# A change to a kernel

A Trainium2 kernel in raw Bass. Each change is traced through the code before it is run; then its result is given, and at the end why.

## The inputs

From the reference program:

~~~python
D_MODEL = 1024
BATCH = 1
SEQ = 512
DEPTH = 1
HEAD_DIM = 64
DIL_GROUPS = ((128, 1), (512, 4), (2048, 16))
DIL_HEADS_PER_GROUP = 4
N_DIL_HEADS = DIL_HEADS_PER_GROUP * len(DIL_GROUPS)
N_SB_HEADS = 8
DIL_WIDTH = N_DIL_HEADS * HEAD_DIM
DIL_OUT_WIDTH = DIL_HEADS_PER_GROUP * HEAD_DIM
SB_WIDTH = N_SB_HEADS * HEAD_DIM
D_FF = 4 * D_MODEL
BLOCK = 128
RMS_EPS = 1e-6
NEG_INF = -1e30
IN_COLS = 3 * DIL_WIDTH + 3 * SB_WIDTH + 2 * D_MODEL
SPLITS = (DIL_WIDTH, 2 * DIL_WIDTH, 3 * DIL_WIDTH,
          3 * DIL_WIDTH + SB_WIDTH, 3 * DIL_WIDTH + 2 * SB_WIDTH, 3 * DIL_WIDTH + 3 * SB_WIDTH,
          3 * DIL_WIDTH + 3 * SB_WIDTH + D_MODEL)
CHUNK = 64
N_META = 16
EPS = 1e-6
POOL_WIDTH = 512
POOL_GROUPS = 4
POOL_GROUP_DIM = POOL_WIDTH // POOL_GROUPS
POOL_WINDOWS = (2, 4, 8, 16)
GLA_HEADS = 4
GLA_DK = 64
GLA_DV = 128
GLA_KEY = GLA_HEADS * GLA_DK
GLA_VAL = GLA_HEADS * GLA_DV
GLA_GATE_RANK = 16
GLA_TAU = 16.0
D_FF_2 = 4 * D_MODEL
def setup_inputs(seed=0):
    out = dict(first_inputs(seed))
    for name, value in second_inputs(seed + 1).items():
        if name != "x":
            out[name + "_2"] = value
    return out
def setup_inputs(seed=0):
    import zlib
    import numpy as np
    out = dict(_drawn_inputs(seed))
    spreads = {}
    factors = {'norm_mix_g': 4.122,
     'b_gate': 8.0,
     'b_gate_2': 3.797,
     'gla_norm_2': 4.107,
     'norm_mlp_g': 4.287}
    for name, (base, spread) in spreads.items():
        noise = np.random.default_rng([zlib.crc32(name.encode()), seed]).standard_normal(out[name].shape)
        drawn = base * np.exp(spread * noise) if base else spread * noise
        out[name] = __import__('jax').numpy.asarray(drawn.astype(out[name].dtype))
    for name, factor in factors.items():
        out[name] = (out[name] * factor).astype(out[name].dtype)
    return out
~~~

## The kernel

This version passes the check below. Parts that the changes do not touch are left out, as marked.

~~~python
from contextlib import ExitStack
import concourse.bass as bass
from concourse import mybir
F32 = mybir.dt.float32
F32R = mybir.dt.float32r
I32 = mybir.dt.int32
BF16 = mybir.dt.bfloat16
U32 = mybir.dt.uint32
ALU = mybir.AluOpType
ACT = mybir.ActivationFunctionType
AX_X = mybir.AxisListType.X
P = 128
DM = 1024
# ... lines 14 to 17 left out
ONE, ALL, REAL = 1, 2, 3
HALF2 = S2 // 2
DH = 64
# ... lines 21 to 25 left out
HB = 256
# ... lines 27 to 31 left out
CH, NCH = 64, 9
PADL = NCH * CH
# ... lines 34 to 36 left out
LEVELS = (64, 32, 16, 8, 4, 2)
# ... lines 38 to 47 left out
T2_MLP = T2_OUT + 8
T_END = T2_MLP + 16 * CHUNKS
N_MIX, N_MERGE, N_MLP, N_HID = 0, 8, 16, 24
N2_MIX = N_HID + 8
N2_POOL, N2_PM, N2_O, N2_M, N2_FFN = N2_MIX + 8, N2_MIX + 12, N2_MIX + 16, N2_MIX + 20, N2_MIX + 28
N2_HID = N2_FFN + 8
def staged(n):
    return n + 1 - sum(KT for n0 in (N_MIX, N_MLP, N2_MIX, N2_FFN) if n0 < n)
def make_loads():
    loads, t = [], 0
    def add(name, at, kt, slabs):
        nonlocal t
        loads.append((name, at, kt, slabs, t))
        t += slabs
    def wide(name, base, tiles, kt=KT):
        n = 2 * KT // kt
        for i in range(0, tiles, n):
            add(name, base + i * P, kt, n)
    wide("w_in", 0, 18)
    wide("w_in", 3 * DIL_W + 3 * SB_W, 8)
    wide("w_in", 3 * DIL_W, 12)
    wide("w_in", 3 * DIL_W + 3 * SB_W + DM, 8)
    wide("w_up_dil", 0, 8, 2)
    wide("w_up_sb", 0, 8, 4)
    wide("w_out", 0, 8)
    assert t == T_MLP
    first_mlp = len(loads)
    for c in range(CHUNKS):
        wide("mlp_in", c * DM, 8)
        for i in range(4):
            add("mlp_out", (c, i), KT, 2)
    assert t == T2
    wide("w_in_2", 768, 2)
    add("w_in_2", 2048, KT, 1)
    wide("w_in_2", 512, 2)
    wide("w_in_2", 0, 4)
    wide("w_in_2", 1024, 4)
    wide("w_in_2", 1536, 4)
    add("pool_mix", 0, 4, 1)
    for i in range(0, 8, 2):
        add("w_in_2", 2064 + i * P, KT, 2)
        add("pool_out", i * P, 4, 2)
    wide("w_in_2", 2064 + DM, 8)
    wide("gla_out", 0, 8, 4)
    wide("w_out_2", 0, 8)
    assert t == T2_MLP
    second_mlp = len(loads)
    for c in range(CHUNKS):
        wide("mlp_in_2", c * DM, 8)
        for i in range(4):
            add("mlp_out_2", (c, i), KT, 2)
    return loads, first_mlp, second_mlp
def make_between():
    between = {t: [] for t in range(T2, T2_MLP)}
    between[T2_LR + 1] += [("gate_up",)]
    between[T2_LR + 2] += [("decay",)]
# ... lines 104 to 110 stand in the diff
            between[t] += [("unit_d", y)]
# ... lines 112 to 118 stand in the diff
    assert t <= T2_GY + 8
    between[T2_GY + 7] += [("kv", 0)]
    between[T2_GY + 8] += [("kv", 1)]
    for j in range(2):
        t = T2_GY + 11 + 4 * j
        between[t] += [("o_mm", j)]
        between[t + 1] += [("o_sq", j)]
        between[t + 2] += [("o_scale", j)]
        between[t + 3] += [("o_norm", 2 * j)]
        between[t + 5] += [("o_norm", 2 * j + 1)]
    return between
def build(nc, d):
    loads, first_mlp, second_mlp = make_loads()
    between = make_between()
    slab = {}
    for p, (_, _, kt, n, t) in enumerate(loads):
        for i in range(n):
            slab[t + i] = (p, i, kt, n)
    def weight_view(name, at, kt, cols):
        if name == "pool_mix":
            return d["w_pool_mix_2"][0].rearrange("g c e -> c g e")
        if name in ("mlp_out", "mlp_out_2"):
            c, i = at
            w = d["w_mlp_out" if name == "mlp_out" else "w_ff2_2"][0]
            return w[c * DM:(c + 1) * DM, i * 256:(i + 1) * 256].rearrange("(k p) n -> p k n", p=P)
        w = d[{"w_in": "w_in", "w_up_dil": "w_up_dil", "w_up_sb": "w_up_sb", "w_out": "w_out",
               "mlp_in": "w_mlp_in", "w_in_2": "w_in_2", "pool_out": "w_pool_out_2",
               "gla_out": "w_gla_out_2", "w_out_2": "w_out_2", "mlp_in_2": "w_ff1_2"}[name]][0]
        return w[:, at:at + cols].rearrange("(k p) n -> p k n", p=P)
    ctx = ExitStack()
    with ctx:
        def sb(name, shape, dt=F32):
            return ctx.enter_context(nc.sbuf_tensor(name, shape, dt))
        def sem(name):
            return ctx.enter_context(nc.semaphore(name))
        X = sb("X", [P, KT, S2])
        AA, BB = sb("AA", [P, 2, KT, S2], F32R), sb("BB", [P, 2, KT, S2], F32R)
        Ah, Al, Bh, Bl = AA[:, 0], AA[:, 1], BB[:, 0], BB[:, 1]
        raw = sb("raw", [P, 2, 2 * DM])
        wh, wl = sb("wh", [P, 2, DM], F32R), sb("wl", [P, 2, DM], F32R)
        F = sb("F", [P, 2, S2])
        SQ = sb("SQ", [P, 2, META + S2])
        SS, RS = sb("SS", [P, S2]), sb("RS", [P, S2])
        RS1 = SS[:, 0:S1]
        ident, ones = sb("ident", [P, P]), sb("ones", [P, P], F32R)
        epsb = sb("epsb", [P, 1])
        vecT = sb("vecT", [P, NVEC])
        halfb = sb("halfb", [P, 16])
        wgu = sb("wgu", [32, 256])
        stat = sb("stat", [P, 5, 16])
        ebe = sb("ebe", [P, 2, NCH])
        masks = sb("masks", [P, 6, CH])
        identb, futureb = sb("identb", [P, P], BF16), sb("futureb", [P, P], BF16)
        AR = 19456
        with nc.sbuf_tensor("arena", [P, AR], F32) as arena:
            pass
# ... lines 175 to 184 left out
        ps = ctx.enter_context(nc.psum_tensor("ps", [P, 8, 512], F32))
# ... lines 186 to 221 left out
        Kn = region(3328, 2, CH * 8)
# ... lines 223 to 225 left out
        st = region(4480, 2, 8 * P)
        On, osq = region(6528, 2, S1), region(3328, 8, P)
        sc = region(7552, 2, S1)
        Vn = region(8576, 5, 4 * P)
        Qs = region(11136, 2, S1)
# ... lines 231 to 295 left out
        d_ready, d_abs, d_exp, qk_ready, mm_done, sc_done = (
            sem("d_ready"), sem("d_abs"), sem("d_exp"), sem("qk_ready"), sem("mm_done"), sem("sc_done"))
        kn_psum, kn_copied, kv_psum, st_done = sem("kn_psum"), sem("kn_copied"), sem("kv_psum"), sem("st_done")
        o_step, o_sq, o_ms, o_sqrt, o_rstd, o_copied, o_turned = (
            sem("o_step"), sem("o_sq"), sem("o_ms"), sem("o_sqrt"), sem("o_rstd"), sem("o_copied"),
# ... lines 301 to 323 left out
        def parity_rows(r):
            return slice(CH - CH * r, 2 * CH - CH * r)
# ... lines 326 to 403 left out
        def class_order(k, dst, src):
            return (dst[:, k, 0:S1].rearrange("p (c i) -> p i c", c=4), src[:, k, 0:S1].rearrange("p (i c) -> p i c", c=4))
# ... lines 406 to 445 left out
        def level_ref(y):
            l, j = y // 2, y % 2
            c0 = 1 if l < len(LEVELS) else 0
            b = LEVELS[l] if l < len(LEVELS) else CH
            at = b // 2 - 1 if l < len(LEVELS) else CH - 1
            v = bS[:, j, c0 * CH:(c0 + 8) * CH].rearrange("p (a b) -> p a b", b=b)
            return v, v[:, :, at:at + 1].to_broadcast([P, S1 // b, b]), b
        U_DIAG, U_END, U_START = 2 * len(LEVELS), 2 * len(LEVELS) + 2, 2 * len(LEVELS) + 4
# ... lines 454 to 459 left out
        def _(sp):
# ... lines 461 to 482 left out
            def mlp_loads(which, w1, w2):
                t0, _, p0 = MLPS[which]
                with sp.Fori(0, CHUNKS - 1) as c:
                    for i in range(8):
                        sp.wait_ge(lo_ready, t0 + 16 * c + 2 * i - 2)
                        if i < 4:
                            src = w1[:, bass.ds(c * DM + i * 256, 256)]
                        else:
                            src = w2[bass.ds(c * DM, DM), (i - 4) * 256:(i - 3) * 256]
                        sp.dma_start(raw[:, (p0 + i) % 2, :].rearrange("p (k n) -> p k n", k=KT),
                                     src.rearrange("(k p) n -> p k n", p=P))\
# ... lines 494 to 537 left out
        def _(pool):
# ... lines 539 to 557 left out
            for c in range(4):
                rows = slice(32 * c, 32 * c + 32)
                pool.iota(DI0[rows, :], pattern=[[-1, 256]], base=P + c, channel_multiplier=4).then_inc(di_ready, 1)
                pool.wait_ge(di_ready, 2 * c + 1)
                pool.iota(DI4[rows, :], pattern=[[-1, 128]], base=96, channel_multiplier=1).then_inc(di_ready, 1)
# ... lines 563 to 599 left out
            def add_block(upper, left, accumulate, landed):
                for i in range(2):
                    src = mlp_block(upper, left)[i * HB:(i + 1) * HB, :].rearrange("(k p) n -> p k n", p=P)
                    if accumulate:
                        pool.dma_start(sum_half(i), src, accum_op=ALU.add).then_inc(landed, 16)
                    else:
                        pool.dma_start(sum_half(i), src).then_inc(landed, 16)
# ... lines 607 to 622 left out
            def s13_sums(which, c, q):
# ... lines 624 to 626 left out
                rows, cols = w[c * DM:(c + 1) * DM, :], slice(q * 256, (q + 1) * 256)
# ... lines 628 to 633 left out
                for o, s in ((0, S3), (1, S1_)):
                    at = slice(q * 256 + o * P, q * 256 + o * P + P)
                    pool.dma_start(blk(sums[:, s]), rows[0:S1, at].rearrange("(k p) n -> p k n", p=P))                        .then_inc(s13_base, 16)
                pool.wait_ge(s13_base, 32 * u + 32)
                for kappa, s in ((0, S3), (1, S1_)):
                    pool.dma_start(blk(sums[:, s]), rows[kappa * S1:(kappa + 1) * S1, right]
                                   .rearrange("(k p) n -> p k n", p=P), accum_op=ALU.add).then_inc(s13_sum[q % 2], 16)
            after(pool.memset(masks[:, :, :], 1.0))
            for i, b in enumerate((32, 16, 8, 4, 2, 1)):
                for h in range(2):
                    v = masks[64 * h:64 * h + 64, i, :].rearrange("p (a b) -> p a b", b=b)
                    after(pool.affine_select(out=v, in_=v, compare_op=ALU.is_ge, fill=0.0, base=0,
                                             pattern=[[-b, CH // b], [0, b]], channel_multiplier=1))
                    after(pool.affine_select(out=v, in_=v, compare_op=ALU.is_ge, fill=0.0, base=b - 1,
                                             pattern=[[b, CH // b], [0, b]], channel_multiplier=-1))
# ... lines 649 to 658 left out
            pool.memset(reset.rearrange("p (a b) -> p a b", b=CH)[:, :, 0:1], 0.0).then_inc(zeros2_ready, 1)
# ... lines 660 to 704 left out
        def _(act):
# ... lines 706 to 718 left out
            def split(n, dst, src):
                act.wait_ge(f_ready, staged(n))
                act.activation(dst, src, ACT.Copy).then_inc(hi_split, 1)
            def square(norm, m, kind):
# ... lines 723 to 725 left out
                src = X[:, m, S2 - width(kind):S2]
                act.activation(SQ[:, f % 2, 0:width(kind)], src, ACT.Square).then_inc(sq_ready, 1)
# ... lines 728 to 859 left out
            def block_high(hi, src, i):
                act.activation(two(hi, i), src, ACT.Copy).then_inc(tw_hi, 1)
            def mlp_tokens():
# ... lines 863 to 911 left out
                def square_out(src, col, n):
                    if n > 0:
                        act.wait_ge(y_sq, n)
                    act.activation(waste[:, 0:src.shape[1]], src, ACT.Square, scale=DM ** -0.5,
# ... lines 916 to 1062 left out
            act.preload_act_table(ACT.Sqrt)
            for m in range(KT):
                if m >= 1:
                    convert(T_OUT + m + 1)
                feed(1, N_MLP + m, m, G_MLP, ONE, Bh, lambda: act.wait_ge(evac_done, T_OUT + m + 1))
            convert(T_MLP + 1)
            stats(1)
            mlp(ONE)
            def decay_exp():
                act.preload_act_table_set(EXP_LN_SET)
                for j in range(2):
                    u, e = UU[:, j, :], E2
                    act.wait_ge(u_ready, 2)
                    if j == 1:
                        act.wait_ge(la_ready, 1)
                    act.activation(e, u, ACT.Abs).then_inc(u_abs, 1)
                    act.wait_ge(u_abs, j + 1)
                    act.activation(e, e, ACT.Exp, scale=-1.0).then_inc(u_exp, 1)
                    act.wait_ge(u_exp, j + 1)
                    act.activation(e, e, ACT.Ln, bias=1.0).then_inc(u_ln, 1)
                for j in range(2):
                    act.wait_ge(bs_ready, j + 1)
                    act.activation(ebe[:, j, :], bS[:, j, CH - 1:PADL:CH], ACT.Exp, scale=1.0 / TAU)\
                       .then_inc(ebe_ready, 1)
            def job(what):
                kind = what[0]
                if kind == "decay":
                    decay_exp()
                elif kind == "v_rows":
                    h = what[1]
                    act.wait_ge(vr_psum, h + 1)
                    act.activation(Vn[:, 0:4, h * P:(h + 1) * P],
                                   ps[:, 6 + h % 2, :].rearrange("p (m d) -> p m d", m=4), ACT.Copy)\
                       .then_inc(vr_copied, 1)
                    if h == 3:
                        act.wait_ge(vr_psum, 5)
                        act.activation(Vn[0:CH, 4, :], ps[0:CH, 6, :], ACT.Copy).then_inc(vr_copied, 1)
                elif kind == "unit_d":
                    y = what[1]
                    l, j = y // 2, y % 2
                    if l == U_DIAG // 2:
                        return
                    x = exp_no(y)
                    e = Ed[:, x % 2, :]
                    if y < U_START:
                        act.wait_ge(d_ready, x + 1)
                        act.activation(e, e, ACT.Abs).then_inc(d_abs, 1)
                        act.wait_ge(d_abs, x + 1)
                        act.activation(e, e, ACT.Exp, scale=-1.0 / TAU).then_inc(d_exp, 1)
                    else:
                        act.wait_ge(qk_ready, y - 2 + 1)
                        act.activation(e, bS[:, j, CH:], ACT.Exp, scale=1.0 / TAU).then_inc(d_exp, 1)
                elif kind == "unit_mm":
                    y = what[1]
                    if U_END <= y < U_START:
                        j = y - U_END
                        act.wait_ge(kn_psum, j + 1)
# ... lines 1120 to 1126 stand in the diff
                        hh, r, i = x // 4, x // 2 % 2, x % 2
                        act.activation(osq[:, x, :], ps[:, 4 + 2 * hh + r, i * P:(i + 1) * P], ACT.Square,
                                       accum_out=stat[:, 0, 8 * j + x:8 * j + x + 1]).then_inc(o_sq, 1)
                elif kind == "o_scale":
                    j = what[1]
                    act.wait_ge(o_ms, j + 1)
                    r = stat[:, 1, 8 * j:8 * j + 8]
                    act.activation(r, r, ACT.Sqrt).then_inc(o_sqrt, 1)
                elif kind == "o_norm":
                    h = what[1]
                    n = N2_O + h
                    split(n, Ah[:, h, 0:S1], F[:, n % 2, 0:S1])
                elif kind == "pool_split":
                    g = what[1]
                    n = N2_POOL + g
                    split(n, Ah[:, g, 0:S1], F[:, n % 2, 0:S1])
            def evac(t):
                if t == T2_PM:
                    for g in range(4):
                        n = N2_PM + g
                        split(n, Ah[:, 4 + g, 0:S1], F[:, n % 2, 0:S1])
                elif T2_R <= t < T2_PM:
                    i = t - T2_R
                    act.wait_ge(evac_done, t + 1)
                    if i >= 2:
                        act.wait_ge(silu_done, i - 1)
                    act.activation(G2[:, i % 2, :], sr[:, i, :], ACT.Tanh, scale=0.5).then_inc(silu_tanh, 1)
                elif T2_GY <= t < T2_GB and (t - T2_GY) % 4 < 2:
                    gate(t, G2[:, (t - T2_GY) % 2, :])
                elif T2_GB <= t < T2_GO:
                    gate(t, GB2[:, t - T2_GB, :])
                elif T2_GO <= t < T2_OUT:
                    n = N2_M + t - T2_GO
                    if t == T2_GO:
                        act.wait_ge(slab_done, T2_GO)
                    split(n, Bh[:, t - T2_GO, 0:S1], F[:, n % 2, 0:S1])
            for t in range(T2, T2_OUT):
                if t > T2:
                    convert(t + 1)
                if t == T2:
                    act.wait_ge(ms_ready, 2)
                    act.activation(RS[:, :], RS[:, :], ACT.Sqrt).then_inc(sqrt_ready, 1)
                    act.activation(RS1, RS1, ACT.Sqrt).then_inc(sqrt1_ready, 1)
                if t > T2:
                    evac(t - 1)
                if t == T2_GO:
                    act.preload_act_table(ACT.Sqrt)
                for what in between[t]:
                    job(what)
            evac(T2_OUT - 1)
            for m in range(KT):
                convert(T2_OUT + m + 1)
                feed(3, N2_FFN + m, m, G_FFN2, REAL, Ah, lambda: act.wait_ge(evac_done, T2_OUT + m + 1))
            convert(T2_MLP + 1)
            stats(3)
            mlp(REAL)
        @block.vector
        def _(dve):
# ... lines 1185 to 1195 left out
            def split(n, lo, src, hi):
                dve.wait_ge(hi_split, n + 1)
                dve.tensor_tensor(lo, src, hi, ALU.subtract).then_inc(act_ready, 1)
# ... lines 1199 to 1225 left out
            def scaled(t, dst, kind, rows=P):
                scale = RS[0:rows, META:S2] if kind == REAL else RS[0:rows, 0:width(kind)]
                dve.wait_ge(slab_done, t + 1)
                dve.tensor_tensor(tokens(dst, kind), dense_psum(t, kind)[0:rows], tokens(scale, kind), ALU.mult)\
# ... lines 1230 to 1424 left out
            def block_low(blocks, src, i, n):
                hi, lo = blocks
                dve.wait_ge(tw_hi, n)
                dve.tensor_tensor(two(lo, i), src, two(hi, i), ALU.subtract).then_inc(tw_lo, 1)
# ... lines 1429 to 1578 left out
            def qkv_a(t, src):
                i = t - T_QKV_A
                dst = qa[:, i, :] if i < 6 else ka[:, i - 6, :]
                if i < 6:
                    return by_block(dst), src.rearrange("p (n r c) -> p n r c", n=4, c=4)
                if i in (6, 7):
                    return dst, src
                return by_class(dst), src.rearrange("p (i c) -> p i c", c=4)
# ... lines 1587 to 1619 left out
            for t in range(T_QKV_A + 3, T_GATE_A + 1):
                if t - 1 < T_V_A:
                    dve.wait_ge(slab_done, t)
                    dst, src = qkv_a(t - 1, dense_psum(t - 1, ONE))
                    dve.tensor_tensor(dst, src, qkv_a(t - 1, RS[:, 0:S1])[1], ALU.mult).then_inc(evac_done, 1)
# ... lines 1625 to 1818 left out
                elif t < T2_OUT:
                    m = t - T2_GO
                    n = N2_M + m
                    f, g = F[:, n % 2, 0:S1], G2[:, m % 2, :]
                    gated(t, 24 + m, GB2[:, m, :], g, REAL)
                    dve.wait_ge(evac_done, t + 1)
                    if m >= 2:
                        dve.wait_ge(act_ready, n - 1)
                    dve.tensor_tensor(f, ma[:, m, :], g, ALU.add).then_inc(f_ready, 1)
            def job(what):
                kind = what[0]
                if kind == "gate_up":
                    for j in range(2):
                        dve.wait_ge(gu_psum, j + 1)
                        dve.tensor_scalar(tokens(UU[:, j, :], 2), ps[:, 4 + 2 * j:6 + 2 * j, 0:HALF2],
                                          vecT[:, B_GATE2 + j:B_GATE2 + j + 1], None, ALU.add).then_inc(u_ready, 1)
                elif kind == "decay":
                    for j in range(2):
                        dve.wait_ge(u_ln, j + 1)
                        dve.scalar_tensor_tensor(out=la[:, j, PAD:PADL], in0=UU[:, j, :], scalar=0.0, in1=E2,
                                                 op0=ALU.min, op1=ALU.subtract).then_inc(la_ready, 1)
                        dve.wait_ge(la_ready, j + 1)
                        dve.tensor_tensor_scan(bS[:, j, :], reset, la[:, j, :], 0.0, ALU.mult, ALU.add)\
                           .then_inc(bs_ready, 1)
                    dve.wait_ge(bs_ready, 2)
                elif kind == "unit_d":
                    y = what[1]
                    if y // 2 == U_DIAG // 2 or y >= U_START:
                        return
                    x = exp_no(y)
                    v, ref, b = level_ref(y)
                    if x >= 2:
                        dve.wait_ge(qk_ready, (y - 2 if y < U_DIAG else y - 4) + 1)
                    dve.tensor_tensor(Ed[:, x % 2, :].rearrange("p (a b) -> p a b", b=b), v, ref, ALU.subtract)\
                       .then_inc(d_ready, 1)
                elif kind == "unit_qk":
                    y = what[1]
                    l, j = y // 2, y % 2
                    if l == U_DIAG // 2:
                        dve.sem_inc(qk_ready, 1)
                        return
                    x = exp_no(y)
                    e = Ed[:, x % 2, :]
                    dve.wait_ge(d_exp, x + 1)
                    if y < U_DIAG:
                        if y >= 2:
                            dve.wait_ge(mm_done, y - 1)
                        dve.tensor_tensor(Qp[:, j, :], q2[:, j, :], e, ALU.mult)
                        dve.tensor_tensor(Kp[:, j, :], k2[:, j, CH:], e, ALU.mult).then_inc(qk_ready, 1)
                    elif y < U_START:
                        dve.wait_ge(mm_done, U_DIAG - 2 + j + 1)
                        dve.tensor_tensor(Kp[:, j, :], k2[:, j, 0:8 * CH], e, ALU.mult).then_inc(qk_ready, 1)
                    else:
                        dve.tensor_tensor(Qs[:, j, :], q2[:, j, :], e, ALU.mult).then_inc(qk_ready, 1)
                    dve.wait_ge(qk_ready, y + 1)
                elif kind == "unit_mm":
                    y = what[1]
# ... lines 1876 to 1883 stand in the diff
                    else:
                        dve.wait_ge(sc_done, y - 1)
                        dve.copy_predicated(
                            dst.rearrange("p h (a b) -> p h a b", b=CH),
                            masks[:, l - 1, :].bitcast(U32).unsqueeze(1).unsqueeze(1).to_broadcast([P, 2, 4, CH]),
                            src.rearrange("p h (a b) -> p h a b", b=CH)).then_inc(sc_done, 1)
                elif kind == "kv":
                    j = what[1]
                    dve.wait_ge(kv_psum, j + 1)
                    dve.wait_ge(ebe_ready, 2)
                    if j == 0:
                        dve.wait_ge(kn_psum, 2)
                    for c in range(8):
                        kv = ps[:, 4 + 2 * j + c % 2, c // 2 * P:(c // 2 + 1) * P]
                        dst = st[:, j, c * P:(c + 1) * P]
                        if c == 0:
                            ins = dve.tensor_copy(dst, kv)
                        else:
                            ins = dve.scalar_tensor_tensor(out=dst, in0=st[:, j, (c - 1) * P:c * P],
                                                           scalar=ebe[:, j, c:c + 1], in1=kv,
                                                           op0=ALU.mult, op1=ALU.add)
                        ins.then_inc(st_done, 1)
                        dve.wait_ge(st_done, 8 * j + c + 1)
                elif kind == "o_scale":
                    j = what[1]
                    r = stat[:, 1, 8 * j:8 * j + 8]
                    dve.wait_ge(o_sq, 8 * j + 8)
                    dve.tensor_scalar(r, stat[:, 0, 8 * j:8 * j + 8], 4.0 / P, 4.0 * EPS, ALU.mult, ALU.add)\
                       .then_inc(o_ms, 1)
                    dve.wait_ge(o_sqrt, j + 1)
                    dve.reciprocal(r, r).then_inc(o_rstd, 1)
                    dve.wait_ge(o_rstd, j + 1)
                    if j == 1:
                        dve.wait_ge(o_turned, 2)
                    for hh in range(2):
                        dve.tensor_tensor(On[:, hh, :].rearrange("p (r i d) -> p r i d", r=2, i=2),
                                          ps[:, 4 + 2 * hh:6 + 2 * hh, 0:2 * P].rearrange("p r (i d) -> p r i d", i=2),
                                          r[:, 4 * hh:4 * hh + 4].rearrange("p (r i) -> p r i", r=2).unsqueeze(3)
                                          .to_broadcast([P, 2, 2, P]), ALU.mult).then_inc(o_copied, 1)
                elif kind == "o_norm":
                    h = what[1]
                    dve.wait_ge(o_turned, h + 1)
                    n = N2_O + h
                    f = F[:, n % 2, 0:S1]
                    for q in range(2):
                        half = slice(q * 4 * CH, (q + 1) * 4 * CH)
                        ins = dve.scalar_tensor_tensor(
                            out=f[:, half].rearrange("p (e t) -> p e t", e=4),
                            in0=ps[:, 1 + 2 * (h % 2), :].rearrange("p (e q t) -> p q e t", e=4, q=2)[:, q],
                            scalar=vecT[:, GLA_G + h:GLA_G + h + 1],
                            in1=sr[:, h, half].rearrange("p (e t) -> p e t", e=4), op0=ALU.mult, op1=ALU.mult)
                    ins.then_inc(f_ready, 1)
                    split(n, Al[:, h, 0:S1], f, Ah[:, h, 0:S1])
                elif kind == "pool_split":
                    g = what[1]
                    w = WINDOWS[g]
                    n = N2_POOL + g
# ... lines 1941 to 1950 left out
            for t in range(T2, T2_OUT + 1):
# ... lines 1952 to 1966 left out
                if t < T2_OUT:
                    for what in between[t]:
# ... lines 1969 to 1980 left out
        def _(pe):
# ... lines 1982 to 2006 left out
            def value_unit(t, Oh, Ol):
# ... lines 2008 to 2010 left out
                for k in range(4):
                    for a in range(4):
                        of = slice(a * P, (a + 1) * P)
                        xh, xl = Oh[:, 4 * half + k, of], Ol[:, 4 * half + k, of]
                        for i, (x, w) in enumerate(((xh, h), (xh, l), (xl, h))):
                            mm = pe.matmul(ps[:, value_banks(t) + a // 2, a % 2 * 256:a % 2 * 256 + 256], x, w[:, k, :],
                                           start=(half == 0 and k == 0 and i == 0 and a % 2 == 0),
                                           stop=(half == 1 and k == 3 and i == 2), skip_group_check=True)
# ... lines 2019 to 2035 left out
            def strassen_chunk(which, c):
# ... lines 2037 to 2044 left out
                def block_product(a, b, bank, first, ready=None, ks=range(4)):
                    for k in ks:
                        if ready is not None:
                            ready(k)
                        for i, (w, x) in enumerate(((a[0], Hh), (a[0], Hl), (a[1], Hh))):
                            mm = pe.matmul(ps[:, bank, 0:HB], w[:, k, :], hidden_part(x, k, b),
                                           start=(first and k == 0 and i == 0), stop=(k == 3 and i == 2),
                                           skip_group_check=True)
# ... lines 2053 to 2097 left out
            def mlp_tokens():
# ... lines 2099 to 2102 left out
                def turn(bank, m0, token, first):
                    for m in range(4):
                        mm = pe.matmul(ps[:, bank, m * P:(m + 1) * P], X[:, m0 + m, META + token:META + token + P],
                                       ident[:, :], is_transpose=True, start=(first and m == 0), stop=False,
                                       skip_group_check=True)
                    return mm
                def token_product(w, b, banks, turned=None):
                    h, l = rows_of(w[0]), rows_of(w[1])
                    first = turned is None
                    for i, bank in enumerate(banks):
                        if turned is not None:
                            turn(bank, turned[0], turned[1] + i * P, False)
                        for k in range(4):
                            xh, xl = (hidden_part(x, k, b)[:, i * P:(i + 1) * P] for x in (Hh, Hl))
                            for n, (x, v) in enumerate(((xh, h), (xl, h), (xh, l))):
                                mm = pe.matmul(ps[:, bank, :], x, v[:, k, :], start=(first and k == 0 and n == 0),
                                               stop=(k == 3 and n == 2), skip_group_check=True)
# ... lines 2120 to 2253 left out
            def dil_scores(u):
# ... lines 2255 to 2257 left out
                for b in range(2):
                    rows = slice(DH * b, DH * b + DH)
                    pe.matmul(ps[:, 2 + b, 0:c1], qa[rows, jp, n * P:(n + 1) * P],
                              ka[rows, jp, (n + 1 - nb) * P:(n + 1) * P], start=True, stop=True)
                for g in (1, 2):
                    i, col = 2 * g + jp, c1 + (g - 1) * w
                    for c in range(4):
                        for b in range(2):
                            rows = slice(DH * b, DH * b + DH)
                            mm = pe.matmul(ps[32 * c:32 * c + 32, 2 + b, col:col + w],
                                           qa[rows, i, n * P + 32 * c:n * P + 32 * c + 32],
                                           ka[rows, i, c * P:c * P + w], start=True, stop=True)
# ... lines 2270 to 2289 left out
            def dil_pv(u):
# ... lines 2291 to 2297 left out
                for i in range(nb):
                    for b in range(2):
                        j = 2 * jp + b
                        pe.matmul(ps[DH * b:DH * b + DH, oa_bank(k), jp * P:(jp + 1) * P],
                                  Vna[:, n + 1 - nb + i, j * DH:(j + 1) * DH], PT[:, b, i * P:(i + 1) * P],
                                  start=(i == 0), stop=False, skip_group_check=True)
                if n < 2 and jp == 0:
                    pe.wait_ge(vs_landed, 64)
                for g in (1, 2):
                    for c in range(4):
                        for b in range(2):
                            j, at = 2 * jp + b, jp * P + 32 * c
                            if n < 2:
                                if g == 2:
                                    mm = pe.matmul(ps[DH * b:DH * b + DH, oa_bank(k), at:at + 32],
                                                   Vs[n][0:2 * w, c, j * DH:(j + 1) * DH],
                                                   PT[0:2 * w, b, c1 + 32 * c:c1 + 32 * c + 32],
                                                   start=False, stop=True, skip_group_check=True)
# ... lines 2316 to 2318 left out
                            mm = pe.matmul(ps[DH * b:DH * b + DH, oa_bank(k), at:at + 32],
                                           Vna[0:w, c, head * DH:(head + 1) * DH], PT[0:w, b, col:col + 32],
                                           start=False, stop=(g == 2), skip_group_check=True)
# ... lines 2322 to 2340 left out
            def sb_scores_mm(w):
# ... lines 2342 to 2346 left out
                for b in range(2):
                    rows = slice(DH * b, DH * b + DH)
                    pe.matmul(ps[:, 2 + b, 0:nk], qb[rows, hp, n * P:(n + 1) * P], kb[rows, hp, 0:nk],
# ... lines 2350 to 2365 left out
            def sb_pv_mm(w):
# ... lines 2367 to 2372 left out
                for i in range(n + 1):
                    for b in range(2):
                        h = 2 * hp + b
                        mm = pe.matmul(ps[DH * b:DH * b + DH, ob_bank(n), hp * P:(hp + 1) * P],
                                       Vnb[:, i, h * DH:(h + 1) * DH], PTb[:, b, i * P:(i + 1) * P],
                                       start=(i == 0), stop=(i == n), skip_group_check=True)
# ... lines 2379 to 2389 left out
                        pe.wait_ge(oa_ready, 4)
                    full_slab(T_UP_A + i - 16, Bh, Bl, 0, ONE)
                if 0 <= i - 2 < 16:
                    sb_turn(i - 2)
                if 0 <= i - 3 < 16:
                    sb_pv_mm(i - 3)
                if i < 16:
                    sb_scores_mm(i)
            for t in range(T_UP_A + SB_STEPS - 16, T_UP_B):
                full_slab(t, Bh, Bl, 0, ONE)
            pe.wait_ge(ob_ready, 4)
            for t in range(T_UP_B, T_OUT):
                full_slab(t, Bh, Bl, 2, ONE)
            for t in range(T_OUT, T_MLP):
                full_slab(t, Ah, Al, 0, ONE, split_ready(N_MERGE) if t == T_OUT else None)
            mlp(ONE)
            def first_stats():
                pe.wait_ge(meta_sums, 2)
                pe.wait_ge(first_lo, 1)
                pe.matmul(ps[:, 7, :], ones[:, :], first_sums_hi[:, 0], start=True, stop=False)
                pe.matmul(ps[:, 7, :], ones[:, :], first_sums_lo[:, 0], start=False, stop=True)
                pe.wait_ge(first_lo, 2)
                pe.matmul(ps[:, 6, :], ones[:, :], first_sums_hi[:, 1], start=True, stop=False)
                pe.matmul(ps[:, 6, :], ones[:, :], first_sums_lo[:, 1], start=False, stop=True)
                pe.matmul(ps[:, 5, 0:META], ones[:, :], meta_sums_hi, start=True, stop=False)
                pe.matmul(ps[:, 5, 0:META], ones[:, :], meta_sums_lo, start=False, stop=True).then_inc(stat_done, 1)
            pe.wait_ge(meta_split, 1)
            slab_with_stats(T2, (Bh, Bl), ALL, split_ready(N2_MIX), first_stats, 6)
            def job(what):
                kind = what[0]
                if kind == "gate_up":
                    pe.wait_ge(evac_done, T2_LR + 1)
                    pe.wait_ge(ms_ready, 2)
                    for j in range(2):
                        for half in range(2):
                            mm = pe.matmul(ps[:, 4 + 2 * j + half, 0:HALF2], wgu[:, j * P:(j + 1) * P],
                                           lr[0:32, half * HALF2:(half + 1) * HALF2], start=True, stop=True)
                        mm.then_inc(gu_psum, 1)
                elif kind == "v_rows":
                    h = what[1]
                    pe.wait_ge(evac_done, T2_V + h + 1)
                    if h >= 2:
                        pe.wait_ge(vr_copied, h - 1)
                    else:
                        pe.wait_ge(u_ready, 2)
                    for m in range(4):
                        mm = pe.transpose(ps[:, 6 + h % 2, m * P:(m + 1) * P], v2[:, h, m * P:(m + 1) * P], ident[:, :])
                    mm.then_inc(vr_psum, 1)
                    if h == 3:
                        pe.wait_ge(vr_copied, 3)
                        for g in range(4):
                            mm = pe.transpose(ps[0:CH, 6, g * P:(g + 1) * P], v2[:, g, 4 * P:PADL], ident[:, :])
                        mm.then_inc(vr_psum, 1)
                elif kind == "unit_mm":
                    y = what[1]
                    l, j = y // 2, y % 2
# ... lines 2446 to 2453 stand in the diff
                        for c in range(8):
# ... lines 2455 to 2461 stand in the diff
                    else:
                        for m in range(4):
                            mm = pe.transpose(ps[:, 6 + j, m * P:(m + 1) * P], Kp[:, j, m * P:(m + 1) * P], ident[:, :])
                        mm.then_inc(kn_psum, 1)
                elif kind == "kv":
                    j = what[1]
                    pe.wait_ge(kn_copied, 2)
                    pe.wait_ge(vr_copied, 5)
                    for c in range(8):
                        i, rows = c // 2, slice(CH * (c % 2), CH * (c % 2) + CH)
                        for hh in range(2):
                            b = 64 * hh
                            mm = pe.matmul(ps[b:b + 64, 4 + 2 * j + c % 2, i * P:(i + 1) * P],
                                           Kn[rows, j, i * P + b:i * P + b + 64],
                                           Vn[rows, i, (2 * j + hh) * P:(2 * j + hh + 1) * P], start=True, stop=True)
                    mm.then_inc(kv_psum, 1)
                elif kind == "o_mm":
                    j = what[1]
                    if j == 0:
                        pe.wait_ge(st_done, 16)
# ... lines 2482 to 2509 stand in the diff
                        pe.wait_ge(f_ready, staged(N2_O + 1))
                    for hh in range(2):
                        pe.wait_ge(o_copied, 2 * j + hh + 1)
                        for r in range(2):
                            for i in range(2):
                                e = 2 * i + r
                                mm = pe.transpose(ps[:, 1 + 2 * hh, e * P:(e + 1) * P],
                                                  On[:, hh, (2 * r + i) * P:(2 * r + i + 1) * P], ident[:, :])
                        mm.then_inc(o_turned, 1)
            for t in range(T2, T2_OUT):
                if t == T2_PM:
                    slab_start(t)
                    pe.wait_ge(vr_copied, 5)
                    h, l = w_slab(wh, t % 2, 4), w_slab(wl, t % 2, 4)
                    for g in range(4):
                        pe.wait_ge(act_ready, N2_POOL + g + 1)
                        for i, (a, b) in enumerate(((h, Ah), (h, Al), (l, Ah))):
                            mm = pe.matmul(pool_bank(g), a[:, g, :], b[:, g, 0:S1], start=(i == 0), stop=(i == 2))
                    mm.then_inc(slab_done, 1)
                elif T2_GY <= t < T2_GB and (t - T2_GY) % 4 >= 2:
                    full_slab(t, Ah, Al, 4, REAL, split_ready(N2_PM))
                elif T2_GO <= t:
                    full_slab(t, Ah, Al, 0, REAL, split_ready(N2_O))
                elif t == T2_LR:
                    slab_start(t)
                    for k in range(KT):
                        for b in (Bh, Bl):
                            for half in range(2):
                                mm = pe.matmul(dense_psum(t, ALL)[:, half, :], w_slab(wh, t % 2, KT)[:, k, :],
                                               b[:, k, half * HALF2:(half + 1) * HALF2],
                                               start=k == 0 and b is Bh, stop=k == KT - 1 and b is Bl)
                    mm.then_inc(slab_done, 1)
                elif t < T2_Q or T2_A <= t < T2_R:
                    if t > T2:
                        full_slab(t, Bh, Bl, 0, ALL)
                else:
                    full_slab(t, Bh, Bl, 0, REAL, None, META)
                for what in between[t]:
                    job(what)
            for t in range(T2_OUT, T2_MLP):
                full_slab(t, Bh, Bl, 0, REAL, split_ready(N2_M) if t == T2_OUT else None)
            mlp(REAL)
_INS = ["x", "norm_mix_g", "w_in", "b_gate", "w_up_dil", "w_up_sb", "w_out", "norm_mlp_g", "w_mlp_in",
        "w_mlp_out", "norm_final_g", "meta_tokens_2", "norm_mix_2", "w_in_2", "w_pool_mix_2", "pool_scale_2",
        "w_pool_out_2", "w_gate_up_2", "b_gate_2", "gla_norm_2", "w_gla_out_2", "w_out_2", "norm_ffn_2",
        "w_ff1_2", "w_ff2_2", "norm_final_2"]
def kernel(**inputs):
    import numpy as _np
    import concourse.bacc as _bacc
    from concourse.bass_utils import run_bass_kernel_spmd as _run
    nc = _bacc.Bacc("TRN2", target_bir_lowering=False, num_devices=1)
    arrays, aps = {}, {}
    for name in _INS:
        a = _np.ascontiguousarray(inputs[name])
        arrays[f"in_{name}"] = a
        aps[name] = nc.dram_tensor(f"in_{name}", a.shape, mybir.dt.from_np(a.dtype), kind="ExternalInput").ap()
# ... lines 2566 to 2569 left out
~~~

## The check

Each version is built for the chip and then run in the instruction-level simulator with its race detector on. The run must end, and the outputs must be finite and agree with the reference within bounds. A version can fail by a data race, a semaphore race, a deadlock, NaN or inf, wrong values, a read of memory that it has not written, or a refusal by the build. The simulator fills memory that was never written with NaN and refuses most reads of bytes that still belong to an earlier tile.

## Change 1, to the kernel above

~~~diff
--- before.py
+++ after.py
@@ -104,7 +104,7 @@
     for g in range(4):
         between[T2_A + 2 * g + 2] += [("pool_split", g)]
         between[T2_V + g + 2] += [("v_rows", g)]
-    units = 2 * (len(LEVELS) + 3)
+    units, paired = 2 * (len(LEVELS) + 3), 2 * (len(LEVELS) + 1)
     t = T2_A
     for y in range(units + 2):
         if y < units:
@@ -112,7 +112,10 @@
         if 0 <= y - 1 < units:
             between[t] += [("unit_qk", y - 1)]
         if 0 <= y - 2 < units:
-            between[t] += [("unit_mm", y - 2)]
+            if y - 2 >= paired:
+                between[t] += [("unit_mm", y - 2)]
+            elif y % 2:
+                between[t] += [("unit_mm", y - 3), ("unit_mm", y - 2)]
         t += 1
         if t == T2_PM:
             t += 1
@@ -1120,7 +1123,7 @@
                         act.activation(Kn[:, j, :], ps[:, 6 + j, :], ACT.Copy).then_inc(kn_copied, 1)
                 elif kind == "o_sq":
                     j = what[1]
-                    act.wait_ge(o_step, 8 * j + 8)
+                    act.wait_ge(o_step, 4 * j + 4)
                     if j == 1:
                         act.wait_ge(o_sq, 8)
                     for x in range(8):
@@ -1876,8 +1879,8 @@
                     l, j = y // 2, y % 2
                     if y >= U_END:
                         return
-                    dve.wait_ge(mm_done, y + 1)
-                    src = ps[:, 4:6, 0:4 * CH]
+                    dve.wait_ge(mm_done, 2 * l + 2)
+                    src = ps[:, 4:6, j * 4 * CH:(j + 1) * 4 * CH]
                     dst = sc[:, j, :].rearrange("p (h x) -> p h x", h=2)
                     if l == 0:
                         dve.tensor_copy(dst, src).then_inc(sc_done, 1)
@@ -2446,8 +2449,8 @@
                     if y >= U_START:
                         return
                     pe.wait_ge(qk_ready, y + 1)
-                    if y >= 1:
-                        pe.wait_ge(sc_done, min(y, U_END))
+                    if y >= 2:
+                        pe.wait_ge(sc_done, min(y - j, U_END))
                     if y < U_END:
                         Q, K = (Qp, Kp) if l < U_DIAG // 2 else (q2, k2)
                         k0 = 0 if l < U_DIAG // 2 else CH
@@ -2455,7 +2458,7 @@
                             i, r = c // 2, c % 2
                             for hh in range(2):
                                 b = 64 * hh
-                                mm = pe.matmul(ps[parity_rows(r), 4 + hh, i * CH:(i + 1) * CH],
+                                mm = pe.matmul(ps[parity_rows(r), 4 + hh, (4 * j + i) * CH:(4 * j + i + 1) * CH],
                                                K[b:b + 64, j, k0 + c * CH:k0 + (c + 1) * CH],
                                                Q[b:b + 64, j, c * CH:(c + 1) * CH], start=True, stop=True)
                         mm.then_inc(mm_done, 1)
@@ -2482,28 +2485,25 @@
                         pe.wait_ge(qk_ready, U_START + 2)
                     else:
                         pe.wait_ge(o_copied, 2)
-                    for i in range(2):
-                        quads = [(4 * q + 2 * i + r, q, r) for r in range(2) for q in range(2)]
-                        for hh in range(2):
-                            h = 2 * j + hh
-                            if i == 1:
-                                pe.wait_ge(o_step, 8 * j + 3 + hh)
-                            for c, q, r in quads:
-                                rows = parity_rows(r)
-                                mm = pe.matmul(ps[CH * q:CH * q + CH, 4 + 2 * hh + r, i * P:(i + 1) * P],
-                                               sc[rows, j, hh * 4 * CH + c // 2 * CH:hh * 4 * CH + (c // 2 + 1) * CH],
-                                               Vn[rows, (c + 1) // 2, h * P:(h + 1) * P],
-                                               start=True, stop=False, skip_group_check=True)
-                            mm.then_inc(o_step, 1)
-                        for hh in range(2):
-                            b = 64 * hh
-                            pe.wait_ge(o_step, 8 * j + 4 * i + 1 + hh)
-                            for c, q, r in quads:
-                                mm = pe.matmul(ps[CH * q:CH * q + CH, 4 + 2 * hh + r, i * P:(i + 1) * P],
-                                               Qs[b:b + 64, j, c * CH:(c + 1) * CH],
-                                               st[b:b + 64, j, c * P:(c + 1) * P],
-                                               start=False, stop=True, skip_group_check=True)
-                            mm.then_inc(o_step, 1)
+                    chunks = [(4 * q + 2 * i + r, i, q, r) for i in range(2) for r in range(2) for q in range(2)]
+                    for hh in range(2):
+                        h = 2 * j + hh
+                        for c, i, q, r in chunks:
+                            rows = parity_rows(r)
+                            mm = pe.matmul(ps[CH * q:CH * q + CH, 4 + 2 * hh + r, i * P:(i + 1) * P],
+                                           sc[rows, j, hh * 4 * CH + c // 2 * CH:hh * 4 * CH + (c // 2 + 1) * CH],
+                                           Vn[rows, (c + 1) // 2, h * P:(h + 1) * P],
+                                           start=(i == 0), stop=False, skip_group_check=True)
+                        mm.then_inc(o_step, 1)
+                    for hh in range(2):
+                        b = 64 * hh
+                        pe.wait_ge(o_step, 4 * j + 1 + hh)
+                        for c, i, q, r in chunks:
+                            mm = pe.matmul(ps[CH * q:CH * q + CH, 4 + 2 * hh + r, i * P:(i + 1) * P],
+                                           Qs[b:b + 64, j, c * CH:(c + 1) * CH],
+                                           st[b:b + 64, j, c * P:(c + 1) * P],
+                                           start=False, stop=True, skip_group_check=True)
+                        mm.then_inc(o_step, 1)
                 elif kind == "o_scale":
                     j = what[1]
                     if j == 1:
~~~

### Trace

1. The hunks, in order.
- `make_between`: adds `paired`; `unit_mm` jobs below `paired` are emitted two at a time on odd `y`.
- ScalarE `o_sq`: the `o_step` wait goes from `8*j+8` to `4*j+4`.
- VectorE `unit_mm`: waits `mm_done >= 2*l+2`, reads columns `j*256:(j+1)*256` of banks 4 and 5 into `sc[:, j]`.
- TensorE `unit_mm`: the `sc_done` wait becomes `min(y-j, U_END)` for `y >= 2`.
- TensorE score matmul: output column moves to `(4*j+i)*CH` in bank `4+hh`.
- TensorE `o_mm`: the `i` loop merges into `chunks`; `start=(i == 0)`; `o_step` rises 4 per `j`; banks 4 to 7.

2. Constants. `len(LEVELS)=6`: `units=18`, `paired=14`, `U_DIAG=12`, `U_END=14`, `U_START=16`. Slot y holds `unit_d y`, `unit_qk y-1`, then the `unit_mm` jobs. Slot 2: none. Slot 3: mm 0, 1. Slot 5: mm 2, 3. Slot 15: mm 12, 13. Slot 16: mm 14. Slot 17: mm 15. Slots 18, 19: mm 16, 17, which return on TensorE. Every unit is emitted once, in rising order; `t` advances as before, so the assert holds.

3. Does the delay deadlock VectorE? `unit_qk y` waits `mm_done >= y-1` for `2 <= y < 12`. Slot 3: qk 2 waits `mm_done >= 1`, that is TensorE mm 0, in slot 3. That job needs `qk_ready >= 1` (qk 0, slot 1) and has no `sc_done` wait. TensorE's slab 3 precedes it and depends on work of earlier slots; VectorE's evacuation lines before the jobs are left out. Slot 4: qk 3 waits `mm_done >= 2`, given in slot 3 by mm 1, needing `qk_ready >= 2` (slot 2). Slot 5: qk 4 waits 3: TensorE mm 2 needs `qk_ready >= 3` (slot 3) and `sc_done >= 2` (VectorE copies 0, 1 in slot 3, both before qk 4). Those copies wait `mm_done >= 2`, met in slot 3. No cycle in the printed lines.

4. End of the chain. Slot 13: qk 12 does `sem_inc(qk_ready, 1)`; the previous qk ended with `wait_ge(qk_ready, 12)`. Mm 10, 11 need `qk_ready` 11, 12 and `sc_done >= 10` (slot 11). Slot 15: qk 14 waits `mm_done >= 11`, met in slot 13. Mm 12, 13 need `qk_ready` 13, 14 (slots 13, 14) and `sc_done >= 12`. Slot 16: qk 15 waits 12; mm 14 waits `sc_done >= 14`, the final count (copies 0 to 13). Mm 15: `min(14, 14)=14`. All counts are reachable.

5. Banks 4 and 5, TensorE against VectorE. Pair l writes only after `sc_done >= 2l`, so both copies of pair l-1 are complete. Pair 0 has no wait; in the old code mm 1 waited `sc_done >= 1` only because of copy 0, which now waits for both. The copies of pair l wait `mm_done >= 2l+2`, so both writes are complete. The Trainium skill, PSUM page, says a collision is per bank and quadrant regardless of address; here no write overlaps a read of these banks in time. Columns: `j=1, i=3` gives 448:512, inside the bank. The reader's slice 256:512 matches. Each matmul has `start=True, stop=True`, and a start clears bits, not data, so unit 2l's scores survive unit 2l+1.

6. Row tiles in the score matmuls. `hh=0` uses operand partitions 0:64 into bank 4, `hh=1` uses 64:128 into bank 5. Units j=0 and j=1 now run back to back, but each bank always receives the same row tile, so the cross-row-tile hazard does not arise.

7. `Qp`, `Kp` reuse. qk y overwrites `Qp[:, j]` after `mm_done >= y-1`, meaning units 0..y-2 are done; unit y-2 is the last reader of that j. qk 14 overwrites `Kp[:, 0]` after 11 (unit 10), qk 15 after 12 (unit 11). Units 12, 13 read `q2`, `k2`. Closed by those waits. `sc[:, j]` ordering on VectorE: `wait_ge(sc_done, y-1)` covers copy y-2, unchanged.

8. Other users of banks 4, 5 columns 256:512. `gate_up` is read under `u_ready`, which precedes `decay`, hence every `qk_ready`. `kv` waits `kn_copied >= 2`, after mm 14, which waits `sc_done >= 14`. `pool_bank` and `dense_psum` are left out; the `T2_PM` matmuls follow `vr_copied >= 5`, and its banks cannot be fixed from the printed lines. The pairing changes which score copy is outstanding at that slab: now the copies of a whole pair, or none, against one before. That is the unresolved point.

9. `o_mm` accumulation bits. Bank `4+2*hh+r`, partitions `64*q:64*q+64`, columns `i*128`. Order in `chunks`: i=0 for (r,q) = (0,0),(0,1),(1,0),(1,1), then i=1. Each bank and quadrant pair gets one `start=True` (i=0), clearing the bank's bits on those two quadrants and setting columns 0:128. The q=1 start touches quadrants 2 and 3 only. The i=1 matmul finds columns 128:256 clear and overwrites. The `Qs`/`st` matmuls then add on both column sets. This is the idiom the Trainium skill, PSUM page, gives: one first matmul per bank and quadrant, disjoint columns. For j=1 the i=0 start clears again. Values are right. `c = 4q+2i+r` matches the old formula.

10. `o_mm` row tiles. First phase: bank `4+2*hh+r` gets rows `parity_rows(r)` only, for both i, so the removed wait `8*j+3+hh`, which separated the second phase of i=0 from the first phase of i=1, guards nothing that remains. Second phase: rows `64*hh` into banks `4+2hh`, `5+2hh`, after `o_step >= 4j+1+hh`. j=0: first phase gives 1 (hh=0), 2 (hh=1); second waits 1, gives 3; waits 2, gives 4. Second phase hh=0 may overlap first phase hh=1, but banks 4, 5 against 6, 7. j=1: 5, 6, waits 5, 6, gives 7, 8. All increments come from TensorE matmuls, which the Trainium skill, TensorE page, says complete in program order.

11. Readers. `o_sq` waits 4, then 8, the totals. VectorE `o_scale` follows `o_sq >= 8j+8`; `o_mm 1` waits `o_copied >= 2`. No other `o_step` wait is printed.

12. Weighing. No printed line shows a deadlock, race or wrong accumulation. The riskiest new access is the i=1 matmul without `start`, closed by the i=0 matmul's `start=(i == 0)` on the same bank and quadrants; next is the unwaited second write of a pair, closed by `dve.wait_ge(mm_done, 2 * l + 2)`. The residual risk lies in the unprinted `pool_bank` and evacuation lines. The forecast is a pass.

Verdict before the run: it passes the check (chance of passing: 80 in 100).

### Result

The version passed the check. It also gave the right result on a Trainium2 chip.

## Why change 1 passed

A near version failed with a data race:

~~~text
PsumBankConflict: PSUM bank conflict (core 0): DVE READ(ps) and the earlier PE WRITE(ps) both use PSUM bank 4, partitions 0-31, and nothing orders them: the earlier instruction is PE instruction #4657 and engine DVE is only synchronized with PE instructions through #4642.
Prior Instruction I-8630 :  PE Matmult out=[dt.float32@ps_set+2496:[[4096, 64], [1, 64]]] in=[dt.float32@arena_set+6464:[[19456, 64], [1, 64]], dt.float32@arena_set+7488:[[19456, 64], [1, 64]]] start_tensor_calc=True stop_tensor_calc=True tile_size=(64, 64) tile_position=(0, 0) 
[cut]
~~~

From that version to this one:

~~~diff
--- before.py
+++ after.py
@@ -1880,5 +1880,5 @@
                     if y >= U_END:
                         return
-                    dve.wait_ge(mm_done, y + 1)
+                    dve.wait_ge(mm_done, 2 * l + 2)
                     src = ps[:, 4:6, j * 4 * CH:(j + 1) * 4 * CH]
                     dst = sc[:, j, :].rearrange("p (h x) -> p h x", h=2)
@@ -2451,5 +2451,5 @@
                     pe.wait_ge(qk_ready, y + 1)
                     if y >= 2:
-                        pe.wait_ge(sc_done, min(y - 1, U_END) if y < U_END else U_END)
+                        pe.wait_ge(sc_done, min(y - j, U_END))
                     if y < U_END:
                         Q, K = (Qp, Kp) if l < U_DIAG // 2 else (q2, k2)
~~~

The riskiest place is banks 4 and 5, which both units of a pair now share: `j=0` writes columns 0:256 and `j=1` writes 256:512. The deciding rule comes from the Trainium skill, page PSUM — Partial Sum Buffer: two engines on one bank and quadrant at once collide even at different addresses. The message applies the same rule.

`dve.wait_ge(mm_done, 2 * l + 2)` keeps it right, because VectorE reads only after both units are written. With `y + 1`, copy 0 waits for `mm_done >= 1`, while unit 1, which has no `sc_done` wait, still writes bank 4. The message fits: offset 2496 is 4·512 + 448, that is `j=1, i=3, hh=0`; `arena_set` appears at 6464 and 7488. The reader is likely the copy of unit 0; the message does not name it. The kernel before the change also had `y + 1`, protected by `pe.wait_ge(sc_done, min(y, U_END))` for `y >= 1`.

`min(y - j, U_END)` closes the other direction: unit 2 waits for 2, both earlier copies. `y - 1` gives 1 there, which counts only the first copy; that change alone is not run.

In `o_mm`, `start=(i == 0)` gives one start per bank and quadrant with disjoint columns, the idiom of that page; the chip run gave the right result.

The trace in hindsight. Step 5 decided it: it tied `mm_done >= 2l+2` and `sc_done >= 2l` to the bank and quadrant rule, the two lines in which the near version differs. 

Steps 3 and 8 rested on left-out lines: VectorE's evacuation code, `pool_bank` and `dense_psum`. The pass settles both for the check: no deadlock arises, and the race detector found no conflict at the `T2_PM` slab. Step 12 ranked the accumulation bits in `o_mm` above the shared score banks; the near version failed at the second of these, which the step also named with its closing line.

To carry over. When two matmul groups are packed into disjoint columns of one PSUM bank and a wait between them is dropped, check that every reader of that bank waits for the last writer of the bank, not only of its own columns. Check also that the next writer waits for all of those readers.
